# A change to a kernel

A Trainium2 kernel in raw Bass. Each change is traced through the code before it is run; then its result is given, and at the end why.

## The inputs

From the reference program:

~~~python
D_MODEL = 1024
BATCH = 1
SEQ = 2048
DEPTH = 1
D_MIX = D_MODEL
D_POOL = D_MIX // 2
POOL_WINDOWS = (2, 4, 8, 16)
N_POOL_GROUPS = len(POOL_WINDOWS)
POOL_GROUP_DIM = D_POOL // N_POOL_GROUPS
D_ATTN = D_MIX - D_POOL
HEAD_DIM = 64
N_HEADS = D_ATTN // HEAD_DIM
Q_BLOCK = 128
D_FF = ((8 * D_MODEL // 3 + 127) // 128) * 128
CONV_WIDTH = 3
EPS = 1e-6
D_IN_PROJ = D_POOL + 3 * D_ATTN
kernel_name = "hymba_pool_stickbreaking_convffn"
_drawn_inputs = setup_inputs
def setup_inputs(seed: int = 0) -> dict:
    key = jax.random.key(seed)
    ks = jax.random.split(key, 20)
    f32 = jnp.float32
    def nrm(k, shape, scale):
        return jax.random.normal(k, shape, f32) * scale
    def gain(k, n):
        return 1.0 + 0.05 * jax.random.normal(k, (DEPTH, n), f32)
    return {
        "x": jax.random.normal(ks[0], (BATCH, SEQ, D_MODEL), f32),
        "norm_mix_pre": gain(ks[1], D_MODEL),
        "w_in": nrm(ks[2], (DEPTH, D_MODEL, D_IN_PROJ), D_MODEL ** -0.5),
        "w_pool": nrm(ks[3], (DEPTH, N_POOL_GROUPS, POOL_GROUP_DIM, POOL_GROUP_DIM), POOL_GROUP_DIM ** -0.5),
        "pool_scale": gain(ks[4], D_POOL),
        "attn_scale": gain(ks[5], D_ATTN),
        "w_out": nrm(ks[6], (DEPTH, D_MIX, D_MODEL), D_MIX ** -0.5),
        "norm_mix_post": gain(ks[7], D_MODEL),
        "norm_ffn_pre": gain(ks[8], D_MODEL),
        "w_up": nrm(ks[9], (DEPTH, D_MODEL, 2 * D_FF), D_MODEL ** -0.5),
        "conv_w": nrm(ks[10], (DEPTH, CONV_WIDTH, 2 * D_FF), CONV_WIDTH ** -0.5),
        "conv_b": nrm(ks[11], (DEPTH, 2 * D_FF), 0.01),
        "w_down": nrm(ks[12], (DEPTH, D_FF, D_MODEL), D_FF ** -0.5),
        "norm_ffn_post": gain(ks[13], D_MODEL),
    }
def setup_inputs(seed=0):
    import zlib
    import numpy as np
    out = dict(_drawn_inputs(seed))
    spreads = {}
    factors = {'conv_b': 7.054}
    for name, (base, spread) in spreads.items():
        noise = np.random.default_rng([zlib.crc32(name.encode()), seed]).standard_normal(out[name].shape)
        drawn = base * np.exp(spread * noise) if base else spread * noise
        out[name] = __import__('jax').numpy.asarray(drawn.astype(out[name].dtype))
    for name, factor in factors.items():
        out[name] = (out[name] * factor).astype(out[name].dtype)
    return out
~~~

## The kernel

This version passes the check below. Parts that the changes do not touch are left out, as marked.

~~~python
from contextlib import ExitStack
import concourse.bass as bass
from concourse import mybir
F32 = mybir.dt.float32
F32R = mybir.dt.float32r
ALU = mybir.AluOpType
ACT = mybir.ActivationFunctionType
AX = mybir.AxisListType
P = 128
BANK = 512
EPS = 1e-6
MASKED_SCORE = -1e30
# ... lines 13 to 250 left out
    for part in range(2):
# ... lines 252 to 260 left out
def phase_projections(nc, a, c, s, hT, w_first, w_split, v_stored, bridge, pooling_rows, first_head, qk_out):
# ... lines 262 to 264 left out
    with ExitStack() as stack:
# ... lines 266 to 287 left out
        with nc.Block() as block:
# ... lines 289 to 367 left out
            def _(dve):
# ... lines 369 to 386 left out
                for b, window in enumerate(POOL_WINDOWS):
                    for t in range(pad):
                        last = dve.memset(ramp[:, t:t + 1], 1.0 / min(t + 1, window))
                    step(last)
# ... lines 391 to 454 left out
def phase_attention(nc, a, c, s, wide, bridge, retired, first_head, qk_out, mixed_out, mix_start):
# ... lines 456 to 466 left out
    last_unit = {(e, q): i for i, (e, q, _, _, _, last) in enumerate(units) if last}
# ... lines 468 to 472 left out
    with ExitStack() as stack:
# ... lines 474 to 502 left out
        def steps(eng, step):
            def behind_of(i, u):
                def behind(lag):
                    v = u - lag
                    if v < 0 and isinstance(i, int) and i == 0 or v >= total:
                        return None
                    return (v, i * total + v) if v >= 0 else (v + total, i * total + v)
                return behind
# ... lines 511 to 537 left out
        with nc.Block() as block:
# ... lines 539 to 590 left out
            def _(act):
# ... lines 592 to 599 left out
                def step(i, u, behind):
# ... lines 601 to 610 left out
                    if behind(hi_lag):
                        v, t = behind(hi_lag)
# ... lines 613 to 623 left out
            def _(pool):
# ... lines 625 to 631 left out
                def sum_v(pair, e):
# ... lines 633 to 636 left out
                    elif pair > 0 or e:
# ... lines 638 to 647 left out
                def step(i, u, behind):
# ... lines 649 to 654 left out
                    if behind(weight_lag):
                        v, t = behind(weight_lag)
# ... lines 657 to 667 left out
            def _(dve):
# ... lines 669 to 677 left out
                def step(i, u, behind):
                    if behind(lo_lag) and not whole[behind(lo_lag)[0]]:
                        v, t = behind(lo_lag)
# ... lines 681 to 685 left out
                    if u < total:
# ... lines 687 to 689 left out
                        if first:
# ... lines 691 to 693 left out
                            elif not isinstance(i, int) or i > 0:
# ... lines 695 to 705 left out
                    if behind(read_lag) and units[behind(read_lag)[0]][5]:
                        v, t = behind(read_lag)
# ... lines 708 to 719 left out
            def _(pe):
# ... lines 721 to 733 left out
                def turn(pair, u, t):
# ... lines 735 to 741 left out
                    elif pair is not None:
# ... lines 743 to 746 left out
                def values(i, u, t):
                    e, q, key, w, first, last = units[u]
# ... lines 749 to 758 left out
                    closes = last or (key == BANK and whole[u + 1])
# ... lines 760 to 765 left out
                def step(i, u, behind):
                    if u < total:
                        scores(i, u)
                    if behind(turn_lag):
                        turn(i if u >= turn_lag else i - 1, *behind(turn_lag))
                    if behind(values_lag):
                        values(i if u >= values_lag else i - 1, *behind(values_lag))
                steps(pe, step)
def phase_mix(nc, a, c, s, wide, bridge, up_start, mixed_out, mix_start):
# ... lines 775 to 779 left out
    with ExitStack() as stack:
# ... lines 781 to 827 left out
        with nc.Block() as block:
# ... lines 829 to 886 left out
            def _(pool):
# ... lines 888 to 906 left out
                def step(t, slot, uses):
# ... lines 908 to 917 left out
                    elif is_tile(t):
# ... lines 919 to 924 left out
                def start_sums():
                    pool.wait_ge(start_w_in, 32)
                    w, half = up_start["w_f"], kc // 2
                    a11, a12, a21, a22 = w[:, 0, 0:half, :], w[:, 0, half:, :], w[:, 1, 0:half, :], w[:, 1, half:, :]
                    s1, s2, s4, s3 = (up_start["sums"][:, i, :, :] for i in range(4))
                    pool.tensor_tensor(s1, a21, a22, ALU.add).then_inc(start_sums_done, 1)
                    pool.wait_ge(start_sums_done, 1)
                    pool.tensor_tensor(s2, s1, a11, ALU.subtract).then_inc(start_sums_done, 1)
                    pool.wait_ge(start_sums_done, 2)
                    pool.tensor_tensor(s4, a12, s2, ALU.subtract).then_inc(start_sums_done, 1)
                    pool.tensor_tensor(s3, a11, a21, ALU.subtract).then_inc(start_sums_done, 1)
# ... lines 936 to 1009 left out
            def _(dve):
# ... lines 1011 to 1027 left out
                def step(t, slot, uses):
# ... lines 1029 to 1046 left out
                    if isinstance(t, int) and t == tiles:
                        left_low(0, up_start["w_f"][:, 0, 0:kc // 2, :], 2)
                        left_low(1, up_start["sums"][:, 0, :, :], 3)
# ... lines 1050 to 1070 left out
                def left_low(i, source, count):
                    dve.wait_ge(start_hi_done, count)
                    dve.tensor_tensor(up_start["a_lo"][:, i, :, :], source, as_f32(up_start["a_hi"][:, i, :, :]), ALU.subtract)
# ... lines 1074 to 1122 left out
DOWN_PASSES = (("a11", "b11", False, 0, 8), ("a12", "b21", True, 0, 8), ("s1", "t1", False, 0, 8), ("s4", "b22", True, 0, 8),
               ("s2", "t2", False, 0, 8), ("s3", "t3", True, 0, 8), ("a22", "t4", True, 0, 4), ("a22", "t4", True, 4, 8))
F_OPERANDS = ("a11", "a12", "a22", "s1", "s2", "s3", "s4")
def f_sums(pool, f, f_sum, sem, first):
    a11, a21, a12, a22 = f[0][:, 0:BANK], f[0][:, BANK:], f[1][:, 0:BANK], f[1][:, BANK:]
    s1, s2, s3, s4 = (f_sum[:, i, :] for i in range(4))
    pool.tensor_tensor(s1, a21, a22, ALU.add).then_inc(sem, 1)
    pool.tensor_tensor(s3, a11, a21, ALU.subtract).then_inc(sem, 1)
    pool.wait_ge(sem, first + 1)
    pool.tensor_tensor(s2, s1, a11, ALU.subtract).then_inc(sem, 1)
    pool.wait_ge(sem, first + 3)
    pool.tensor_tensor(s4, a12, s2, ALU.subtract).then_inc(sem, 1)
F_SUM_ORDER = ((0, "s1"), (2, "s3"), (1, "s2"), (3, "s4"))
def phase_down(nc, a, c, s, out, down, bridge):
# ... lines 1137 to 1146 left out
    with ExitStack() as stack:
# ... lines 1148 to 1155 left out
        last = n.sb("down_last", [P, 4, BANK])
# ... lines 1157 to 1197 left out
        for g, (p, k) in enumerate(steps):
# ... lines 1199 to 1207 left out
            behind = g - t4_lag - first_step[4]
            if 0 <= behind < n_k:
                count_t += 1
                t4_made[behind] = count_t
# ... lines 1212 to 1226 left out
        with nc.Block() as block:
            @block.sync
            def _(sp):
                for sem in y_out:
                    sp.sem_inc(sem, 16)
                def load(g):
# ... lines 1233 to 1249 left out
                    elif right == "t1":
                        sp.dma_start(b_f[slot][:, :, :].rearrange("p h n -> p (h n)"), rows[0]).then_inc(b_in[slot], 16)
                    elif right == "t2":
                        sp.dma_start(b_f[slot][:, 0, :], rows[1, :, BANK:]).then_inc(b_in[slot], 16)
                    elif right == "t3":
# ... lines 1255 to 1305 left out
            def _(pool):
# ... lines 1307 to 1330 left out
                def gain_first(t):
                    pool.wait_ge(dve_evac, moved_by_dve(6, t))
                    pool.tensor_tensor(c2[:, t, 0:BANK], last[:, t % 4, :], gain[:, 0:BANK], ALU.mult).then_inc(gained, 1)
# ... lines 1334 to 1350 left out
            def _(act):
# ... lines 1352 to 1393 left out
                def second_rows(t):
                    act.wait_ge(dve_evac, moved_by_dve(6, t))
                    rows_whole(1, last[:, t % 4, :], t)
# ... lines 1397 to 1419 left out
            def _(dve):
# ... lines 1421 to 1431 left out
                def move(p, t):
                    tile_ended(dve, p, t)
                    first, second = c2[:, t, 0:BANK], c2[:, t, BANK:]
                    to, other = {2: (second, first), 3: (c1[:, t, BANK:], first), 4: (c1[:, t, BANK:], c1[:, t, BANK:]),
                                 5: (second, second)}.get(p, (last[:, t % 4, :], first))
                    if p == 2:
                        dve.wait_ge(act_evac, moved_by_act(0, t))
                    elif p == 4:
                        dve.wait_ge(dve_evac, moved_by_dve(3, t))
                    elif p == 5:
                        dve.wait_ge(dve_evac, moved_by_dve(2, t))
                    elif p == 7:
# ... lines 1444 to 1476 left out
                    if k == 0 and 3 <= p <= 5:
                        for t in range(n_t):
                            move(p - 1, t)
                    if k == 0 and p == 6:
                        for t in range(4):
                            move(5, t)
                    if 1 <= k < 5 and p == 6:
                        move(5, k + 3)
                    if k == 1 and p == 7:
                        for t in range(4):
                            move(6, t)
                    if p == 5 and k >= 3:
                        rows_done(0, k - 3)
                for t in range(4):
                    rows_done(1, t)
                for t in range(4, n_t):
                    move(7, t)
                    rows_done(1, t)
            @block.tensor
            def _(pe):
                def products(g, t):
                    p, k = steps[g]
                    first, adds = DOWN_PASSES[p][3], DOWN_PASSES[p][2]
                    left, columns = left_of(g)
                    high, low = right_halves(g)
                    at = columns.start + (t - first) * P
                    for j, (x, w) in enumerate(((hi, high), (hi, low), (lo, high))):
                        m = pe.matmul(ps[t][:, :], x[left][:, at:at + P], w, start=(not adds and k == 0 and j == 0),
                                      stop=(k == n_k - 1 and j == 2), skip_group_check=adds)
                    if k == n_k - 1:
                        m.then_inc(tile_done, 1)
                    return m
                for g, (p, k) in enumerate(steps[:by_tile]):
                    first, end = DOWN_PASSES[p][3:5]
                    if g:
                        pe.wait_ge(split_done, both_halves(g))
                    for t in range(first, end):
                        if k == 0 and 1 <= p <= 2:
                            pe.wait_ge(act_evac, moved_by_act(p - 1, t))
                        elif k == 0 and p >= 3:
                            pe.wait_ge(dve_evac, moved_by_dve(min(p, 6) - 1, t))
                        m = products(g, t)
                    if k < n_k - 1:
                        m.then_inc(k_done, 1)
                for t in range(*DOWN_PASSES[-1][3:5]):
                    for g in range(by_tile, len(steps)):
                        if t == DOWN_PASSES[-1][3]:
                            pe.wait_ge(split_done, both_halves(g))
# ... lines 1525 to 1530 stand in the diff
    n_ff = a["n_ff2"] // 2
    parts = seq // span
    units = parts * n_ff
    with ExitStack() as stack:
        n = Names(nc, stack)
        x_hi = list(up_start["x_hi"])
        x_lo = list(up_start["x_lo"]) + [n.sb("x_t3_lo", [P, half, BANK], F32R)[:, :, :]]
        even_out, b22_out, sums_out, x_sum_done = (up_start[x] for x in ("even_out", "b22_out", "sums_out", "x_sum_done"))
        x8, pair_sums = up_start["x8"], a["tiles"] // 2
        b11, b21, b12, b22, t1, t2, t3, t4 = range(8)
        x_t4 = n.sb("x_t4", [P, kc, BANK], F32R)
        x_hi.append(x_t4[:, 0:half, :])
        x_lo.append(x_t4[:, half:, :])
        w_f = [up_start["w_f"], bridge[:, :, :].rearrange("p a (b n) -> p (a b) n", n=P).rearrange("p (h k) n -> p h k n", h=2)]
        rest = [n.sb(f"wu_{x}1", [P, 4, half, P], F32R) for x in ("hi", "lo")]
        a_hi = [up_start["a_hi"][:, i, :, :] for i in range(3)] + [rest[0][:, i, :, :] for i in range(4)]
        a_lo = [up_start["a_lo"][:, i, :, :] for i in range(3)] + [rest[1][:, i, :, :] for i in range(4)]
        sums = up_start["sums"]
        cols, taps = down["cols"], down["taps"]
        conv = down["conv"]
        f, f_sum = down["f"], down["f_sum"]
        f_out, s_out, f_sum_done = down["f_out"], down["s_out"], down["f_sum_done"]
        q = [n.sb(f"up_q{i}", [P, BANK]) for i in range(2)]
        v = n.sb("up_v", [P, BANK])
        carry = n.sb("up_carry", [P, 2, 2, n_ff])
        gate_even, value_last, gate_odd_ps, value_chain = (
            [n.ps(f"{x}{i}", [P, BANK]) for i in range(2)] for x in ("gate_even_ps", "value_odd_ps", "gate_odd_ps", "value_chain_ps"))
        w_in_, x_in = n.sems("wu_in", 2), up_start["x_in"]
        start_in, start_w_in, start_hi_done = n.sem("down_start_in"), n.sem("down_start_w_in"), n.sem("down_hi_done")
        names = ("wu_sum_done", "wu_hi_done", "wu_done", "x_hi_done", "x_done", "product_done", "q_done", "v_done", "gate_even_done",
                 "gate_part_done", "gate_odd_done", "value_odd_done", "value_even_done", "gate_tap_done", "value_tap_done",
                 "gate_conv", "value_conv", "silu_done", "f_done", "taps_done", "carried")
        (wu_sum_done, wu_hi_done, wu_done, x_hi_done, x_done, product_done, q_done, v_done, gate_even_done,
         gate_part_done, gate_odd_done, value_odd_done, value_even_done, gate_tap_done, value_tap_done,
         gate_conv, value_conv, silu_done, f_done, taps_done, carried) = (n.sem(x) for x in names)
        w_cols = a["w_up"][0].rearrange("(c p) (h b n) -> b p h c n", p=P, h=2, n=P)
        columns = c["cols"][:, 0:4 * a["n_ff2"]].rearrange("p (k h j) -> p k h j", k=4, h=2)
        def column(kind, h, e):
            return taps[:, e, kind, h, :]
        def w_at(part, e):
            return e if part == 0 else 1 - e
        def loaded(part, pair):
            return 32 * pair + (32 if part == 0 else 0)
        def left_source(operand, part, e):
            w = w_f[w_at(part, e)]
            return {"a11": w[:, 0, 0:half, :], "a12": w[:, 0, half:, :], "a22": w[:, 1, half:, :], "s1": sums[:, 0, :, :],
                    "s2": sums[:, 1, :, :], "s4": sums[:, 2, :, :], "s3": sums[:, 3, :, :]}[operand]
        def multiplied(u, product):
            if product == "a11b11":
                return 1 if isinstance(u, int) and u == 0 else 7 * u
            at_the_end = isinstance(u, int) and u == units - 1 and product == "a22t4"
            return 7 * u + (1 if at_the_end else 2) + UP_ORDER.index(product)
        def split_of(u, operand):
            return 7 * u + UP_LEFT.index(operand) + 1
        def used_by(operand):
            return {"a11": "a11b11", "s1": "s1t1", "a12": "a12b21", "s2": "s2t2", "s4": "s4b22", "s3": "s3t3", "a22": "a22t4"}[operand]
        def tiles_of(h, odd):
            return cols[:, h, 2:].rearrange("p (k two n) -> p k two n", two=2, n=P)[:, :, odd, :]
        def tiled(bank):
# ... lines 1590 to 1596 stand in the diff
                    for e in range(2):
                        unit(i * 2 + (part * n_ff + e), part, i * 2 + e, e, i + part * (n_ff // 2))
                for j in range(n_ff - 2, n_ff):
                    unit(part * n_ff + j, part, j, j % 2, part * (n_ff // 2) + j // 2)
        def block_of(part, j):
            if part == 0:
                return j
            return n_ff - 1 - j if isinstance(j, int) and j < 2 else j - 2
        def next_block(u, part, j):
# ... lines 1606 to 1611 stand in the diff
            return isinstance(u, int) and part > 0 and u == part * n_ff
        def is_last(u):
            return isinstance(u, int) and u == units - 1
        def is_first(u):
            return isinstance(u, int) and u == 0
        with nc.Block() as block:
            @block.sync
            def _(sp):
                for sem in f_out + [s_out]:
                    sp.sem_inc(sem, 16)
                sp.sem_inc(w_in_[0], 32)
                def load_w(j, e):
                    for h in range(2):
                        sp.dma_start(w_f[e][:, h, :, :], w_cols[j][:, h, :, :]).then_inc(w_in_[e], 16)
                def load_x(part, operand):
                    sp.dma_start(as_f32(x_lo[operand]), s["x7"][operand][:, :, part * BANK:(part + 1) * BANK]).then_inc(x_in[operand], 16)
                load_x(0, 5)
                load_w(1, 1)
                load_x(0, 6)
                for k, (block, operand) in enumerate(((t1, 1), (t3, 5), (t2, 3), (t4, 6))):
                    sp.wait_ge(x_sum_done, 4 * (pair_sums - 1) + (k + 5))
                    sp.dma_start(s["x7"][operand][:, :, (pair_sums - 1) * P:pair_sums * P], x8[:, block, :, :]).then_inc(sums_out, 16)
                def next_x(u, part, first, end):
                    for operand, product in list(enumerate(("a11b11", "s1t1", "a12b21", "s2t2", "s4b22", "s3t3", "a22t4")))[first:end]:
                        sp.wait_ge(product_done, multiplied(u, product))
                        load_x(part + 1, operand)
                def unit(u, part, j, e, pair):
                    near_end = isinstance(j, int) and j >= n_ff - 2
                    if at_part_end(u, part):
                        sp.wait_ge(even_out, stored(pair_sums, 32))
                        next_x(u, part, 0, 1)
                        sp.wait_ge(b22_out, stored(pair_sums))
                        sp.wait_ge(sums_out, stored(pair_sums, 64))
                        next_x(u, part, 1, 4)
                    elif not near_end:
                        sp.wait_ge(wu_done, split_of(u, "a22"))
                        load_w(block_of(part, j + 2), w_at(part, e))
                    if not is_first(u):
                        store(u - 1, part, j, e, pair)
                    if at_part_end(u, part):
                        next_x(u, part, 4, 7)
                def place(operand, part, row):
                    return s["f7"][F_OPERANDS.index(operand), row][:, part * BANK:(part + 1) * BANK]
                def store(u, part, j, e, pair):
                    before = part - 1 if isinstance(j, int) and j == 0 else part
                    done_pair = pair - (1 - e)
                    row = done_pair - before * (n_ff // 2)
                    was_turned = turned(before, j - 1) if isinstance(j, int) and j > 0 else False
                    if before > 0:
                        row = n_ff // 2 - 1 if was_turned else row - 1
                    sp.wait_ge(f_done, u + 1)
                    if (1 - e if was_turned else e):
                        store_even(before, row)
                    else:
                        store_odd(before, row)
                    if e:
                        return
                    for k, (i, operand) in enumerate(F_SUM_ORDER):
                        sp.wait_ge(f_sum_done, done_pair * 4 + (k + 5))
                        sp.dma_start(place(operand, before, row), f_sum[:, i, :]).then_inc(s_out, 16)
                def store_even(part, row):
                    sp.dma_start(place("a11", part, row), f[0][:, 0:BANK]).then_inc(f_out[0], 16)
                def store_odd(part, row):
                    sp.dma_start(place("a12", part, row), f[1][:, 0:BANK]).then_inc(f_out[1], 16)
                    sp.dma_start(place("a22", part, row), f[1][:, BANK:]).then_inc(f_out[1], 16)
                units_of(sp, unit)
                sp.wait_ge(f_out[0], stored(units // 2))
                sp.wait_ge(product_done, multiplied(units - 1, "s1t1"))
                sp.dma_start(as_f32(down["lo"][:, 0:a["d"]]), s["f7"][F_OPERANDS.index("a11"), 0]).then_inc(start_in, 16)
                sp.wait_ge(wu_done, 7 * units)
                sp.dma_start(down["b_f"], a["w_down"][0][0:P, 0:BANK]).then_inc(start_w_in, 16)
                sp.wait_ge(start_in, 16)
                sp.wait_ge(start_w_in, 16)
            @block.gpsimd
            def _(pool):
                pool.sem_inc(wu_sum_done, 4)
                pool.sem_inc(f_sum_done, 4)
                def last_x_sums():
                    def total(out, plus, other, op):
                        pool.wait_ge(sums_out, stored(pair_sums - 1, 64))
                        pool.tensor_tensor(x8[:, out, :, :], x8[:, plus, :, :], x8[:, other, :, :], op).then_inc(x_sum_done, 1)
                    total(t1, b12, b11, ALU.subtract)
                    total(t3, b22, b12, ALU.subtract)
                    pool.wait_ge(x_sum_done, 4 * (pair_sums - 1) + 6)
# ... lines 1696 to 1702 stand in the diff
                    a11, a12, a21, a22 = w[:, 0, 0:half, :], w[:, 0, half:, :], w[:, 1, 0:half, :], w[:, 1, half:, :]
                    s1, s2, s4, s3 = (sums[:, i, :, :] for i in range(4))
                    pool.wait_ge(w_in_[w_at(part, e)], loaded(part, pair))
                    pool.wait_ge(wu_done, split_of(u - 1, "s1"))
                    pool.tensor_tensor(s1, a21, a22, ALU.add).then_inc(wu_sum_done, 1)
                    pool.wait_ge(wu_done, split_of(u - 1, "s2"))
                    pool.wait_ge(wu_sum_done, 4 * u + 1)
                    pool.tensor_tensor(s2, s1, a11, ALU.subtract).then_inc(wu_sum_done, 1)
                    pool.wait_ge(wu_done, split_of(u - 1, "s4"))
                    pool.wait_ge(wu_sum_done, 4 * u + 2)
                    pool.tensor_tensor(s4, a12, s2, ALU.subtract).then_inc(wu_sum_done, 1)
                    pool.wait_ge(wu_done, split_of(u - 1, "s3"))
                    pool.tensor_tensor(s3, a11, a21, ALU.subtract).then_inc(wu_sum_done, 1)
                def unit(u, part, j, e, pair):
                    if at_part_end(u, part):
                        pool.wait_ge(wu_sum_done, 4 * u + 4)
                        pool.sem_inc(wu_sum_done, 4)
                        left_sums(u + 2, part + 1, e, pair + 1)
                    elif not (is_last(u) or past_part_end(u, part)):
                        left_sums(u + 1, part, 1 - e, pair + e)
                    if e == 0 and not is_first(u):
                        pool.wait_ge(f_done, u)
                        pool.wait_ge(s_out, stored(pair - 1, 64))
                        f_sums(pool, f, f_sum, f_sum_done, pair * 4)
                units_of(pool, unit)
            @block.scalar
            def _(act):
                def left_half(u, part, e, operand, pair):
                    if operand in ("a11", "a12", "a22"):
                        act.wait_ge(w_in_[w_at(part, e)], loaded(part, pair))
                    else:
                        act.wait_ge(wu_sum_done, 4 * u + ("s1", "s2", "s4", "s3").index(operand) + 1)
                    if not is_first(u):
                        act.wait_ge(product_done, multiplied(u - 1, used_by(operand)))
                    act.activation(a_hi[UP_LEFT.index(operand)], left_source(operand, part, e), ACT.Copy).then_inc(wu_hi_done, 1)
                def right_half(part, operand):
                    act.wait_ge(x_in[operand], 16 * part + 16)
                    act.activation(x_hi[operand], as_f32(x_lo[operand]), ACT.Copy).then_inc(x_hi_done, 1)
                def keep_q(u, e):
                    act.wait_ge(product_done, multiplied(u, "a11b11"))
                    if not (isinstance(u, int) and u < 2):
                        act.wait_ge(value_even_done, u - 1)
                    act.activation(q[e][:, :], gate_even[e][:, :], ACT.Copy).then_inc(q_done, 1)
                def tap(h, e, sem):
                    act.activation(conv[h], cols[:, h, 2:], ACT.Identity, scale=column(3, h, e), bias=column(0, h, e)).then_inc(sem, 1)
                def value_tap(u, e):
                    act.wait_ge(value_even_done, u + 1)
                    act.wait_ge(taps_done, u + 1)
                    tap(1, e, value_tap_done)
                def unit(u, part, j, e, pair):
                    last, first = is_last(u), is_first(u)
# ... lines 1754 to 1759 stand in the diff
                        left_half(u, part, e, "a22", pair)
                    if ends:
                        act.wait_ge(wu_hi_done, 7 * u + 5)
                        act.sem_inc(wu_hi_done, 7)
                    if start and not first:
                        right_half(part, 5)
                    if not first:
                        value_tap(u - 1, 1 - e)
                    if goes_on:
                        left_half(u + 1, part, 1 - e, "a11", pair + e)
                    if start:
                        right_half(part, 6)
                    if goes_on:
                        left_half(u + 1, part, 1 - e, "s1", pair + e)
                    if ends:
                        right_half(part + 1, 0)
                    act.wait_ge(product_done, multiplied(u, "a12b21"))
                    if not first:
                        act.wait_ge(gate_conv, 2 * u)
                    act.activation(tiles_of(0, 0), tiled(gate_even[e]), ACT.Copy).then_inc(gate_even_done, 1)
                    if goes_on:
                        left_half(u + 1, part, 1 - e, "a12", pair + e)
                        left_half(u + 1, part, 1 - e, "s2", pair + e)
                        left_half(u + 1, part, 1 - e, "s4", pair + e)
                    if ends:
                        right_half(part + 1, 1)
                        right_half(part + 1, 2)
                    if last:
                        act.wait_ge(start_in, 16)
                        act.activation(down["hi"][:, 0:a["d"]], as_f32(down["lo"][:, 0:a["d"]]), ACT.Copy).then_inc(start_hi_done, 1)
# ... lines 1790 to 1795 stand in the diff
                    if first:
                        act.wait_ge(even_out, stored(pair_sums, 32))
                        act.wait_ge(b22_out, stored(pair_sums))
                        act.wait_ge(sums_out, stored(pair_sums, 64))
                    else:
                        act.wait_ge(f_done, u)
                    tap(0, e, gate_tap_done)
                    if goes_on:
# ... lines 1804 to 1810 stand in the diff
                    act.wait_ge(gate_conv, 2 * u + 2)
                    act.activation(conv[0], conv[0], ACT.Silu).then_inc(silu_done, 1)
                left_half(0, 0, 0, "a12", 0)
                right_half(0, 2)
                left_half(0, 0, 0, "s2", 0)
                keep_q(0, 0)
                right_half(0, 3)
                left_half(0, 0, 0, "s4", 0)
                right_half(0, 4)
                left_half(0, 0, 0, "s3", 0)
                units_of(act, unit)
            @block.vector
            def _(dve):
                dve.sem_inc(wu_done, 2)
                dve.sem_inc(x_done, 2)
                def copy_taps(j, e):
                    dve.tensor_scalar(taps[:, e, :, :, :], columns[:, :, :, bass.ds(j, 1)], 1.0, None, ALU.mult).then_inc(taps_done, 1)
                def left_low(u, part, e, operand):
                    i = UP_LEFT.index(operand)
                    dve.wait_ge(wu_hi_done, 7 * u + i - 1)
                    dve.tensor_tensor(a_lo[i], left_source(operand, part, e), as_f32(a_hi[i]), ALU.subtract).then_inc(wu_done, 1)
                def right_low(part, operand):
                    dve.wait_ge(x_hi_done, 7 * part + (operand - 1))
                    dve.tensor_tensor(x_lo[operand], as_f32(x_lo[operand]), as_f32(x_hi[operand]), ALU.subtract).then_inc(x_done, 1)
                def shifted(h, e, tap_done, u, conv_done):
                    for back, kind in ((1, 2), (2, 1)):
                        if back == 1:
                            dve.wait_ge(tap_done, u + 1)
                        else:
                            dve.wait_ge(conv_done, 2 * u + 1)
                        dve.scalar_tensor_tensor(out=conv[h], in0=cols[:, h, 2 - back:2 - back + span], scalar=column(kind, h, e),
                                                 in1=conv[h], op0=ALU.mult, op1=ALU.add).then_inc(conv_done, 1)
                def value_even(u, e):
                    dve.wait_ge(product_done, multiplied(u, "a22t4"))
                    dve.tensor_tensor(tiles_of(1, 0), tiled(value_chain[e]), tiled(q[e]), ALU.add).then_inc(value_even_done, 1)
                def f_of(u, row, pair):
                    dve.wait_ge(silu_done, u + 1)
                    dve.wait_ge(value_conv, 2 * u + 2)
                    dve.wait_ge(f_out[row], stored(pair, 16 * (1 + row)))
                    dve.wait_ge(f_sum_done, pair * 4 + 4)
                    dve.tensor_tensor(f[row], conv[0], conv[1], ALU.mult).then_inc(f_done, 1)
                def f_in_front(u, part, j, e, pair):
                    was_turned = turned(part, j - 1) if isinstance(j, int) and j > 0 else False
                    f_of(u - 1, e if was_turned else 1 - e, pair - (1 - e))
                def keep_v(u, e):
                    dve.wait_ge(product_done, multiplied(u, "s1t1"))
                    dve.wait_ge(q_done, u + 1)
                    dve.tensor_tensor(v[:, :], value_last[e][:, :], q[e][:, :], ALU.add).then_inc(v_done, 1)
                def gate_part(u, e):
                    dve.wait_ge(product_done, multiplied(u, "s2t2"))
                    dve.wait_ge(v_done, u + 1)
                    dve.tensor_tensor(tiles_of(0, 1), tiled(value_chain[e]), tiled(v), ALU.add).then_inc(gate_part_done, 1)
                def carried_columns(u, part, j):
                    if part > 0:
                        if past_part_end(u, part):
                            dve.wait_ge(carried, n_ff + 1)
                        dve.wait_ge(value_conv, 2 * u)
# ... lines 1868 to 1873 stand in the diff
                    dve.wait_ge(gate_part_done, u + 1)
                    dve.tensor_tensor(tiles_of(0, 1), tiled(gate_odd_ps[e]), tiles_of(0, 1), ALU.add).then_inc(gate_odd_done, 1)
                def end_of_span(u, part, j, e, pair):
                    dve.wait_ge(wu_done, split_of(u, "a22"))
                    dve.sem_inc(wu_done, 7)
                    shifted(1, 1 - e, value_tap_done, u - 1, value_conv)
                    keep_v(u, e)
                    f_in_front(u, part, j, e, pair)
                    copy_taps(next_block(u, part, j), 1 - e)
                    gate_part(u, e)
# ... lines 1884 to 1891 stand in the diff
                    right_low(part + 1, 3)
                    right_low(part + 1, 4)
                def start_of_span(u, part, j, e, pair):
                    right_low(part, 5)
                    keep_v(u, e)
                    gate_part(u, e)
                    left_low(u + 1, part, 1 - e, "a11")
                    shifted(1, 1 - e, value_tap_done, u - 1, value_conv)
                    carried_columns(u, part, j)
                    right_low(part, 6)
                    value_odd(u, e)
                    left_low(u + 1, part, 1 - e, "s1")
                    f_in_front(u, part, j, e, pair)
                    copy_taps(next_block(u, part, j), 1 - e)
                def unit(u, part, j, e, pair):
                    last, first = is_last(u), is_first(u)
                    starts = past_part_end(u, part)
                    if not first:
                        value_even(u - 1, 1 - e)
                    if part < parts - 1 and not first:
                        dve.wait_ge(value_even_done, u)
                        dve.tensor_copy(carry[:, :, :, bass.ds(j - 1, 1)], cols[:, :, span:span + 2].unsqueeze(3)).then_inc(carried, 1)
                    elif starts:
                        dve.wait_ge(value_even_done, u)
                        dve.tensor_copy(carry[:, :, :, n_ff - 1:n_ff], cols[:, :, span:span + 2].unsqueeze(3)).then_inc(carried, 1)
                    if not (starts or first):
                        left_low(u, part, e, "a22")
                    if at_part_end(u, part):
                        end_of_span(u, part, j, e, pair)
                        return
                    if first:
                        keep_v(u, e)
                        gate_part(u, e)
                        right_low(part, 5)
                        left_low(u, part, e, "a22")
                        copy_taps(next_block(u, part, j), 1 - e)
                        left_low(u + 1, part, 1 - e, "a11")
                        right_low(part, 6)
                        value_odd(u, e)
# ... lines 1931 to 1937 stand in the diff
                        shifted(1, 1 - e, value_tap_done, u - 1, value_conv)
                        carried_columns(u, part, j)
                        value_odd(u, e)
                        left_low(u + 1, part, 1 - e, "s1")
                        f_in_front(u, part, j, e, pair)
                        copy_taps(next_block(u, part, j), 1 - e)
                    else:
# ... lines 1945 to 1956 stand in the diff
                    if last:
                        dve.wait_ge(start_hi_done, 1)
                        dve.tensor_tensor(down["lo"][:, 0:a["d"]], as_f32(down["lo"][:, 0:a["d"]]), as_f32(down["hi"][:, 0:a["d"]]), ALU.subtract)
                    gate_odd(u, e)
                    if not last:
                        left_low(u + 1, part, 1 - e, "s4")
# ... lines 1963 to 1969 stand in the diff
                    shifted(0, e, gate_tap_done, u, gate_conv)
                    if not last:
                        left_low(u + 1, part, 1 - e, "s3")
                dve.memset(cols[:, :, 0:2], 0.0).then_inc(carried, 1)
                copy_taps(0, 0)
                left_low(0, 0, 0, "a12")
                right_low(0, 2)
                left_low(0, 0, 0, "s2")
                right_low(0, 3)
                left_low(0, 0, 0, "s4")
                right_low(0, 4)
                left_low(0, 0, 0, "s3")
                units_of(dve, unit)
                value_even(units - 1, 1)
            @block.tensor
            def _(pe):
                def product(bank, left, right, adds=False):
                    for k in range(half):
                        for t, (w, x) in enumerate(((a_hi, x_hi), (a_hi, x_lo), (a_lo, x_hi))):
                            m = pe.matmul(bank[:, :], w[left][:, k, :], x[right][:, k, :],
                                          start=(not adds and k == 0 and t == 0), stop=(k == half - 1 and t == 2), skip_group_check=adds)
                    m.then_inc(product_done, 1)
                def ready(u, operand, part):
                    i = UP_LEFT.index(operand)
                    pe.wait_ge(wu_done, split_of(u, operand))
                    pe.wait_ge(x_done, 7 * part + i + 1)
                def opening(u, e, part):
                    ready(u, "a11", part)
                    if not (isinstance(u, int) and u < 2):
                        pe.wait_ge(gate_even_done, u - 1)
                    product(gate_even[e], 0, 0)
                def unit(u, part, j, e, pair):
                    last, begins = is_last(u), isinstance(u, int) and u < 2
                    ready(u, "s1", part)
                    if not begins:
                        pe.wait_ge(v_done, u - 1)
                    product(value_last[e], 1, 1)
                    ready(u, "a12", part)
                    pe.wait_ge(q_done, u + 1)
                    product(gate_even[e], 2, 2, adds=True)
                    ready(u, "s2", part)
                    if not begins:
                        pe.wait_ge(value_even_done, u - 1)
                    product(value_chain[e], 3, 3)
                    ready(u, "s4", part)
                    if not begins:
                        pe.wait_ge(gate_odd_done, u - 1)
                    product(gate_odd_ps[e], 4, 4)
# ... lines 2018 to 2020 left out
                    if not last:
# ... lines 2022 to 2030 left out
    a.update(d=d, seq=seq, tiles=seq // P, kc=d // P, d_in=a["w_in"].shape[2], d_pool=a["pool_scale"].shape[1],
             d_attn=a["attn_scale"].shape[1], n_ff2=a["conv_b"].shape[1] // P, conv_width=a["conv_w"].shape[1])
# ... lines 2033 to 2049 left out
        c.update(ident=n.sb("ident", [P, P]), ident_r=n.sb("ident_r", [P, P], F32R), not_before=n.sb("not_before", [P, P], F32R))
# ... lines 2051 to 2092 left out
        cols, taps = m.sb("up_cols", [P, 2, 2 + 2 * BANK]), m.sb("taps", [P, 2, 4, 2, 1])
# ... lines 2094 to 2116 left out
~~~

## The check

Each version is built for the chip and then run in the instruction-level simulator with its race detector on. The run must end, and the outputs must be finite and agree with the reference within bounds. A version can fail by a data race, a semaphore race, a deadlock, NaN or inf, wrong values, a read of memory that it has not written, or a refusal by the build. The simulator fills memory that was never written with NaN and refuses most reads of bytes that still belong to an earlier tile. The race detector takes semaphore waits and drains, with what follows from them, as order. Queue order serves between TensorE's matmuls and transposes, except in the row-tile case below; on another engine it does not order a compute instruction's write after an earlier compute instruction's read, whatever the distance. It also counts as data races, when nothing orders them, two engines on one PSUM bank and 32-partition quadrant, reads included; two matmuls from different row tiles of one tiling mode into one bank and quadrant; and two Pool instructions in which different Q7 cores both read or both write the same 16 partitions, the cores being counted from each operand's start partition. A wait on an engine's compute instruction covers its earlier compute instructions. Most reads of SBUF or PSUM bytes last written under another tensor's name are refused, padding included.

## Change 1, to the kernel above

~~~diff
--- before.py
+++ after.py
@@ -1525,6 +1525,7 @@
                         products(g, t)
 UP_ORDER = ("s1t1", "a12b21", "s2t2", "s4b22", "s3t3", "next a11b11", "a22t4")
 UP_LEFT = ("a11", "s1", "a12", "s2", "s4", "s3", "a22")
+CATCH_UP = (4, 6)
 def phase_up(nc, a, c, s, bridge, up_start, down):
     kc, seq = a["kc"], a["seq"]
     half, span = kc // 2, 2 * BANK
@@ -1590,7 +1591,7 @@
             return bank[:, :].rearrange("p (k n) -> p k n", n=P)
         def units_of(eng, unit):
             for part in range(parts):
-                written = 4 if part > 0 else 2
+                written = CATCH_UP[part]
                 for j in range(written):
                     unit(part * n_ff + j, part, j, j % 2, part * (n_ff // 2) + j // 2)
                 with eng.Fori(written // 2, n_ff // 2 - 1) as i:
@@ -1606,6 +1607,8 @@
             return block_of(part + 1, 0) if at_part_end(u, part) else block_of(part, j + 1)
         def turned(part, j):
             return part > 0 and isinstance(j, int) and j < 2
+        def behind(part, j):
+            return isinstance(j, int) and 1 <= j < CATCH_UP[part]
         def at_part_end(u, part):
             return isinstance(u, int) and part < parts - 1 and u == (part + 1) * n_ff - 1
         def past_part_end(u, part):
@@ -1696,7 +1699,7 @@
                     total(t2, b22, t1, ALU.subtract)
                     pool.wait_ge(x_sum_done, 4 * (pair_sums - 1) + 7)
                     total(t4, b21, t2, ALU.subtract)
-                pool.wait_ge(x_done, 5)
+                pool.wait_ge(x_done, 6)
                 last_x_sums()
                 def left_sums(u, part, e, pair):
                     w = w_f[w_at(part, e)]
@@ -1754,6 +1757,7 @@
                     start = first or past_part_end(u, part)
                     ends = at_part_end(u, part)
                     goes_on = not (ends or last)
+                    q_first = first or behind(part, j)
                     if first:
                         right_half(part, 5)
                     if not start or first:
@@ -1790,6 +1794,8 @@
                         act.wait_ge(start_w_in, 16)
                         act.wait_ge(product_done, multiplied(u, "a12b21"))
                         act.activation(down["hi"][:, a["d"]:], down["b_f"], ACT.Copy).then_inc(start_hi_done, 1)
+                    if q_first:
+                        keep_q(u + 1, 1 - e)
                     act.wait_ge(gate_even_done, u + 1)
                     act.wait_ge(gate_odd_done, u + 1)
                     act.wait_ge(taps_done, u + 1)
@@ -1804,7 +1810,7 @@
                         left_half(u + 1, part, 1 - e, "s3", pair + e)
                     if ends:
                         right_half(part + 1, 3)
-                    if not last:
+                    if not (last or q_first):
                         keep_q(u + 1, 1 - e)
                     if ends:
                         right_half(part + 1, 4)
@@ -1868,6 +1874,8 @@
                         dve.tensor_copy(cols[:, :, 0:2].unsqueeze(3), carry[:, :, :, bass.ds(block_of(part, j), 1)]).then_inc(carried, 1)
                 def value_odd(u, e):
                     dve.wait_ge(product_done, multiplied(u, "s3t3"))
+                    if not is_first(u):
+                        dve.wait_ge(value_conv, 2 * u)
                     dve.tensor_tensor(tiles_of(1, 1), tiled(value_chain[e]), tiled(v), ALU.add).then_inc(value_odd_done, 1)
                 def gate_odd(u, e):
                     dve.wait_ge(product_done, multiplied(u, "s4b22"))
@@ -1884,8 +1892,8 @@
                     right_low(part + 1, 0)
                     right_low(part + 1, 1)
                     gate_odd(u, e)
+                    value_odd(u, e)
                     right_low(part + 1, 2)
-                    value_odd(u, e)
                     dve.wait_ge(carried, 1)
                     dve.wait_ge(gate_odd_done, u + 1)
                     shifted(0, e, gate_tap_done, u, gate_conv)
@@ -1931,7 +1939,7 @@
                         left_low(u + 1, part, 1 - e, "s1")
                     elif starts:
                         start_of_span(u, part, j, e, pair)
-                    elif past_part_end(u - 1, part):
+                    elif behind(part, j):
                         keep_v(u, e)
                         gate_part(u, e)
                         left_low(u + 1, part, 1 - e, "a11")
@@ -1945,12 +1953,13 @@
                         shifted(1, 1 - e, value_tap_done, u - 1, value_conv)
                         carried_columns(u, part, j)
                         keep_v(u, e)
+                        if not last:
+                            left_low(u + 1, part, 1 - e, "a11")
+                            left_low(u + 1, part, 1 - e, "s1")
+                        gate_part(u, e)
                         f_in_front(u, part, j, e, pair)
                         if not last:
                             copy_taps(next_block(u, part, j), 1 - e)
-                            left_low(u + 1, part, 1 - e, "a11")
-                            left_low(u + 1, part, 1 - e, "s1")
-                        gate_part(u, e)
                     if not last:
                         left_low(u + 1, part, 1 - e, "a12")
                         left_low(u + 1, part, 1 - e, "s2")
@@ -1963,7 +1972,7 @@
                     if last:
                         dve.wait_ge(start_hi_done, 2)
                         dve.tensor_tensor(down["lo"][:, a["d"]:], down["b_f"], as_f32(down["hi"][:, a["d"]:]), ALU.subtract)
-                    if not (first or starts or past_part_end(u - 1, part)):
+                    if not (first or starts or behind(part, j)):
                         value_odd(u, e)
                     dve.wait_ge(carried, u + 2 if part > 0 else 1)
                     dve.wait_ge(gate_odd_done, u + 1)
~~~

### Trace

1. Hunks in order.
 - `CATCH_UP = (4, 6)`: a constant.
 - `units_of`: written-out units go from 2 to 4 (part 0) and from 4 to 6 (part 1).
 - `behind(part, j)`: literal j with 1 <= j < CATCH_UP[part].
 - Pool: `x_done` wait 5 becomes 6.
 - Scalar: `q_first`; for those units `keep_q(u + 1, 1 - e)` moves ahead of the gate tap. Touches `q`, `gate_even`, `q_done`.
 - `value_odd`: new wait `value_conv >= 2 * u`, except at unit 0.
 - `end_of_span`: `value_odd` swaps with `right_low(part + 1, 2)`.
 - Vector: the branch once for `past_part_end(u - 1, part)` now serves `behind`.
 - General branch: `a11`/`s1` left lows and `gate_part` move ahead of `f_in_front` and `copy_taps`.
 - Late `value_odd` is skipped for `behind`.

2. Sizes and loops. D_FF = 22*128 = 2816, so n_ff = 22, parts = 2048/1024 = 2, units = 44. Part 0: literal j = 0..3, Fori i = 2..9 giving j = 4..19, literals 20 and 21. Part 1: literals 0..5, i = 3..9 giving j = 6..19, literals 20 and 21. Each unit occurs once. At j = 4 in part 1, `store` gives `was_turned` = `turned(1, 3)` = False and row − 1, as the loop form does; `block_of(1, 4)` = 2 = j − 2. Indexing is consistent.

3. Can the Pool wait hang? `x_done` starts at 2; operands 2, 3, 4 make 5 and `right_low(0, 5)` makes 6. On Vector that follows `keep_v(0)` and `gate_part(0)`, which need s1t1 and s2t2 of unit 0 and `q_done` 1, all fed by the prologue. `right_half(0, 5)` opens Scalar's unit 0, and `load_x(0, 5)` stands first in SP's loads, ahead of its `x_sum_done` waits. None of these needs a new Pool sum. No cycle.

4. Can the early `keep_q(u + 1)` hang? It waits `product_done` 7(u+1), the opening of u+1 inside PE's unit u. The opening needs `wu_done >= 7(u+1)+1`. Vector reaches `left_low(u + 1, ..., "a11")` in `behind` after `keep_v` and `gate_part`; its `wu_hi_done` 7u+6 comes from Scalar's early `left_half(u + 1, ..., "a11")`. `gate_even_done >= u` was given in Scalar's unit u−1. Before the opening PE has s4b22 (`gate_odd_done >= u - 1`, two units back) and s3t3. The lines for s3t3 are left out; its bank `value_chain[e]` has to have been read by `gate_part(u)`, which comes before Scalar's gate tap is needed.

5. Trips of that wait. u = 0: product 7, no `value_even_done` wait; Vector does `copy_taps`, then `left_low(1, ..., "a11")`, with no dependence on the tap. u = 1: `value_even_done >= 1`, given by `value_even(0)` at the head of Vector's unit 1. u = 3: `keep_q(4)` early; u = 4 in the loop does `keep_q(5)` late, so none is doubled or lost. u = 22 and u = 21 are neither `first` nor `behind`, so theirs stay late. `q_done` counts stay one per unit.

6. Is `q` or its bank raced? `keep_q(u+1)` overwrites `q[1-e]`, last read by `keep_v(u-1)` and `value_even(u-1)`; the wait `value_even_done >= u` covers both. The first write of `q[1]` has no reader before it. It now also precedes the `even_out`, `b22_out` and `sums_out` waits of unit 0, so could `up_q1` share bytes with a store in flight? It is a fresh `n.sb` allocation beside `q[0]`, which was already written before those waits. The allocations of the mixing phase are left out, so nothing printed supports that overlap. On `gate_even[1-e]`, PE's a12b21 of u+1 waits `q_done >= u+2`; no PSUM conflict.

7. `behind` in part 0 is new. At u = 1..3 the carry copy runs first and reads `cols[:, :, span:span + 2]`, that is columns 1024 and 1025, inside the last odd tile. `gate_part(u)` then overwrites `tiles_of(0, 1)`, the same bytes for h = 0, before any `shifted(1)`. Queue order does not protect a write after a read on Vector. The closing line is `dve.wait_ge(v_done, u + 1)`: `keep_v(u)` was issued after the carry copy and after `shifted(0)` of u−1, and a wait on an engine's compute instruction covers its earlier compute instructions.

8. `value_odd(u)` in that branch overwrites h = 1 odd tiles read by `shifted(1)` of u−1. In part 0 `carried_columns` does nothing, so its `value_conv` wait is absent. Does that leave a race? The added `dve.wait_ge(value_conv, 2 * u)` supplies it: `shifted` increments twice a unit, so u−1 ends at 2u. Scalar's value tap is ordered through `value_tap_done`. `shifted(1)` is issued earlier in every non-first path, so the wait can be met.

9. `keep_v(u)` first in the branch overwrites `v`, read by `value_odd(u-1)`. In part 0 the carry copy's `value_even_done >= u` covers it. In part 1, j = 2..5 has no carry copy. `keep_v` waits product 7u+2, which PE finishes after a22t4 of u−1. PE's wait on `value_odd_done` before that product stands in left-out lines; no printed line waits on that semaphore, and a22t4 goes to the bank that `value_odd` reads. The verdict does not assume it absent.

10. General branch: `gate_part(u)` no longer follows `f_in_front`, whose `silu_done >= u` and `value_conv >= 2u` ordered earlier reads of `cols`. What replaces them? `shifted(1)` of u−1 comes first, and its second pass waits `value_conv >= 2(u-1)+1`, an increment by a Vector instruction after both `shifted(0)` of u−1 and the carry copy. That covers their reads. Scalar's gate tap of u−1 is behind `gate_tap_done`, awaited by `shifted(0)`.

11. `copy_taps` in the general branch overwrites `taps[:, 1 - e]`, read by `shifted(1)`. `f_in_front` still stands directly before it with `value_conv >= 2u`. Both `left_low` calls moved earlier wait `wu_hi_done` 7u+6 and 7u+7, given by Scalar in unit u before anything that needs `f_done` u. The `s1` sum comes from Pool's `left_sums(u + 1)`, issued ahead of that unit's `f_sums`. The `wu_done` order a22(u), a11, s1, a12 is unchanged.

12. `end_of_span`: `value_odd(21)` waits s3t3 of unit 21, which needs only part-0 right halves, so it does not depend on `right_low(1, 2)`. `value_conv >= 42` follows from its earlier `shifted(1)` of unit 20. `x_done` increments keep their order.

13. Later counts. `carried`: memset 1, 21 copies in part 0 make 22, the copy at u = 22 makes 23, and its `carried_columns` makes 24 = u+2, matching the wait. For j = 1..5 of part 1 each unit adds one. `value_odd` runs once per unit: early in first, start and `behind`, late otherwise; `end_of_span` returns with its own.

14. Weighing. No printed line yields a race, cycle, changed value or illegal operand. The riskiest new access is `gate_part` writing the carried columns at u = 1..3, closed by `v_done >= u + 1`; next is `value_odd`, closed by the added `value_conv` wait. Residual doubt rests on left-out PE waits and allocation. The forecast is a pass.

Verdict before the run: it passes the check (chance of passing: 86 in 100).

### Result

The version passed the check. It also gave the right result on a Trainium2 chip.

## Why change 1 passed

A near version failed with a data race:

~~~text
RaceCondition: Single-core race (core 0)
WRITE(up_cols) without proper synchronization with prior op READ(up_cols) which is DVE instruction #1060, but this WRITE is only synchronized with DVE instructions through #1059.
[cut]
~~~

From that version to this one:

~~~diff
--- before.py
+++ after.py
@@ -1875,4 +1875,6 @@
                 def value_odd(u, e):
                     dve.wait_ge(product_done, multiplied(u, "s3t3"))
+                    if not is_first(u):
+                        dve.wait_ge(value_conv, 2 * u)
                     dve.tensor_tensor(tiles_of(1, 1), tiled(value_chain[e]), tiled(v), ALU.add).then_inc(value_odd_done, 1)
                 def gate_odd(u, e):
~~~

Change 1 sends units 1 to 3 of part 0 into the `behind` branch. There `value_odd(u, e)` overwrites the odd tiles of `cols[:, 1]` soon after `shifted(1, 1 - e, value_tap_done, u - 1, value_conv)` reads them. Between them stands `carried_columns`, but its body runs only under `if part > 0`, so in part 0 it waits for nothing. The added `dve.wait_ge(value_conv, 2 * u)` closes this: two increments a unit put the second shifted read of unit u − 1 at exactly 2u.

The near version lacks only that wait. Its message says a write of `up_cols` is synchronized only through DVE #1059, while the earlier read is #1060. The second pass of `shifted` waits for `2 * u + 1`, which reaches the first pass but not the second; #1059 and #1060 are likely the two passes, though the message names no helper or unit.

Before the change these units took the general branch, where `f_in_front` waited `value_conv` to 2u ahead of the late `value_odd`; the old early branch was for part 1, where `carried_columns` holds that wait. The deciding rule comes from the check: queue order on Vector does not order a write after an earlier read.

The trace in hindsight. The forecast was right. Step 8 decided it: `carried_columns` does nothing in part 0, and the added wait at 2u supplies the order. Step 14 ranks the `gate_part` write above this one; the near run shows the `value_odd` write as the one that broke. Step 9 left `v` to unseen PE waits, yet printed lines close it: in an early-branch unit `dve.wait_ge(gate_odd_done, u + 1)` follows `value_odd`, and in a general unit the next `shifted(1, ...)` waits on its own first pass, issued after `value_odd`. Step 9's "j = 2..5 has no carry copy" also holds for j = 1. Steps 4 and 6 rested partly on left-out lines, for s3t3 and for the place of `q`; the pass settles both for the check.

To carry over. When more loop trips are routed into a special branch, check that every wait inside its helpers still runs for those trips: a Vector write after an earlier Vector read needs a wait that reaches the last of those reads, or an explicit drain.
